# A change to a kernel

A Trainium2 kernel in Tile. Each change is traced through the code before it is run; then its result is given, and at the end why.

## The inputs

From the reference program:

~~~python
D_MODEL = 1024
BATCH = 1
SEQ = 512
DEPTH = 2
N_MEM = 256
HEAD_DIM = 64
MIX_WIDTH = 3 * D_MODEL // 4
MIX_HEADS = MIX_WIDTH // HEAD_DIM
MEM_HEADS = 4
MEM_WIDTH = MEM_HEADS * HEAD_DIM
NSA_KV_GROUPS = 4
NSA_GROUP_SIZE = MIX_HEADS // NSA_KV_GROUPS
KV_WIDTH = NSA_KV_GROUPS * HEAD_DIM
CMP_BLOCK = 32
CMP_STRIDE = 16
CMP_HIDDEN = 2 * HEAD_DIM
SEL_BLOCK = 64
SEL_TOPN = 16
WINDOW = 512
NSA_Q_BLOCK = 64
FORCE_SCORE = 1.0e4
NSA_IN = MIX_WIDTH + 6 * KV_WIDTH + 3 * MIX_HEADS + MEM_WIDTH
DECAY_LORA = 64
ICLR_LORA = 64
GATE_LORA = 160
RW_SHIFT = 3 * MIX_WIDTH + DECAY_LORA + ICLR_LORA + GATE_LORA
RW_IN = RW_SHIFT + MEM_WIDTH
GN_EPS = 64e-5
FFN_HIDDEN = -(-8 * D_MODEL // (3 * 256)) * 256
N_NSA = (DEPTH + 1) // 2
N_RWKV = DEPTH // 2
RMS_EPS = 1e-6
NEG_INF = -1e30
DEPTH_2 = 1
MEM_LEN = 256
D_MIX = D_MODEL
SSD_DIM = D_MIX // 2
SSD_HEAD_DIM = 64
SSD_HEADS = SSD_DIM // SSD_HEAD_DIM
SSD_GROUPS = 2
SSD_STATE = 64
CONV_K = 4
CHUNK = 128
SB_HEAD_DIM = 64
def setup_inputs(seed=0):
    out = dict(first_inputs(seed))
    for name, value in second_inputs(seed + 1).items():
        if name != "x":
            out[name + "_2"] = value
    return out
def setup_inputs(seed=0):
    import zlib
    import numpy as np
    out = dict(_drawn_inputs(seed))
    spreads = {}
    factors = {'norm_mem': 7.57,
     'rw_w2': 8.0,
     'rw_k_k': 2.924,
     'rw_lnx_b': 5.107,
     'norm_mix_g_2': 2.809,
     'conv_b_2': 4.397,
     'ssd_norm_g_2': 6.049,
     'sb_norm_g_2': 5.12,
     'norm_xa_g_2': 8.0,
     'norm_mem_g_2': 8.0,
     'norm_ff_g_2': 10.319,
     'final_g_2': 8.081}
    for name, (base, spread) in spreads.items():
        noise = np.random.default_rng([zlib.crc32(name.encode()), seed]).standard_normal(out[name].shape)
        drawn = base * np.exp(spread * noise) if base else spread * noise
        out[name] = __import__('jax').numpy.asarray(drawn.astype(out[name].dtype))
    for name, factor in factors.items():
        out[name] = (out[name] * factor).astype(out[name].dtype)
    return out
~~~

## The kernel

This version passes the check below. Parts that the changes do not touch are left out, as marked.

~~~python
from contextlib import ExitStack
import numpy as np
import concourse.bass as bass
import concourse.tile as tile
from concourse import mybir
from concourse._compat import with_exitstack
F32 = mybir.dt.float32
F32R = mybir.dt.float32r
AF = mybir.ActivationFunctionType
ALU = mybir.AluOpType
AX = mybir.AxisListType
PSUM = bass.MemoryType.PSUM
S = 512
D = 1024
KD = D // 128
FH = 2816
N_MEM = 256
# ... lines 18 to 25 left out
    return np.asarray(s, dtype=np.float32)
def head_order():
    return [(2 * gp + half) * 3 + r for gp in range(2) for r in range(3) for half in range(2)]
class Pack:
# ... lines 30 to 33 left out
    def dram(self, shape, make):
        name = f"in_{self.n}_dram"
        self.n += 1
        t = self.nc.dram_tensor(name, list(shape), F32, kind="ExternalInput").ap()
        self.jobs.append((name, tuple(shape), make))
        return t
    def arrays(self, inputs):
        out = {}
        for name, shape, make in self.jobs:
            a = np.ascontiguousarray(make(inputs))
            assert a.shape == shape and a.dtype == np.float32, (name, a.shape, shape, a.dtype)
            out[name] = a
        return out
class Kern:
    def __init__(self, ctx, tc, pack, out):
        self.ctx, self.tc, self.nc, self.pack, self.out = ctx, tc, tc.nc, pack, out
        ent = ctx.enter_context
        self.cp = ent(tc.tile_pool(name="consts", bufs=1))
        self.wp = ent(tc.tile_pool(name="weights", bufs=2))
        self.tp = ent(tc.tile_pool(name="tiles", bufs=1))
        self.sp = ent(tc.tile_pool(name="small", bufs=4))
# ... lines 55 to 61 stand in the diff
        return f"{s}_{self.count}"
    def t(self, tag, shape=(128, S), dtype=F32):
        return self.tp.tile(list(shape), dtype, name=self.uid(tag), tag=tag, bufs=self.bufs[tag])
    def small(self, shape, tag, bufs=4):
        pool = self.sp if tag in ("rcol", "rbc") else self.php
        return pool.tile(list(shape), F32, name=self.uid(tag), tag=tag, bufs=bufs)
    def ph(self, shape, tag, bufs=1, dtype=F32):
        return self.php.tile(list(shape), dtype, name=self.uid(tag), tag=tag, bufs=bufs)
    def const(self, shape):
        return self.cp.tile(list(shape), F32, name=self.uid("c"))
    def psum(self, tag="g", shape=(128, S)):
        if tag in ("g", "n"):
            return self.pp.tile(list(shape), F32, name=self.uid(tag), tag=tag, bufs={"g": 2, "n": 1}[tag])
        return self.phs.tile(list(shape), F32, name=self.uid(tag), tag=tag, bufs=self.phs_bufs[tag])
    def load_const(self, array):
        array = np.ascontiguousarray(array, np.float32)
        t = self.ph(array.shape, self.uid("const"))
        self.nc.gpsimd.dma_start(t, self.pack.dram(array.shape, lambda inputs: array))
        return t
    def load_vecs(self, specs):
        total = sum(n for _, n, _ in specs)
        t = self.const((128, total))
        fs = [f for _, _, f in specs]
        self.nc.scalar.dma_start(t, self.pack.dram((128, total), lambda inputs: np.concatenate(
            [f(inputs) for f in fs], axis=1)))
        at = 0
        self.v = {}
        for name, n, _ in specs:
            self.v[name] = t[:, at:at + n]
            at += n
    def stream(self, specs):
        nc = self.nc
        groups, cur = [], []
        for s in specs:
            if cur and sum(c[1] * c[2] for c in cur) + s[1] * s[2] > 2048:
                groups.append(cur)
                cur = []
            cur.append(s)
        if cur:
            groups.append(cur)
        for gr in groups:
            size = sum(c[1] * c[2] for c in gr)
            def make(inputs, gr=gr):
                parts = []
                for f, nk, ncol in gr:
                    a = f(inputs)
                    assert a.shape == (nk * 128, ncol), (a.shape, nk, ncol)
                    parts.append(a.reshape(nk, 128, ncol).transpose(1, 0, 2).reshape(128, nk * ncol))
                return np.concatenate(parts, axis=1)
            raw = self.wp.tile([128, 2048], F32, name=self.uid("wr"), tag="wr")
            nc.sync.dma_start(raw[:, :size], self.pack.dram((128, size), make))
            at = 0
            for _, nk, ncol in gr:
                n = nk * ncol
                hi = self.wp.tile([128, 1024], F32R, name=self.uid("wh"), tag="wh")
                lo = self.wp.tile([128, 1024], F32R, name=self.uid("wl"), tag="wl")
                r = raw[:, at:at + n]
                nc.scalar.activation(hi[:, :n], r, AF.Copy)
                nc.vector.tensor_tensor(lo[:, :n], r, hi[:, :n].bitcast(F32), op=ALU.subtract)
                at += n
                yield (hi[:, :n].rearrange("p (k c) -> p k c", k=nk),
                       lo[:, :n].rearrange("p (k c) -> p k c", k=nk))
    def mm3(self, out, a, b, start, stop):
        mm = self.nc.tensor.matmul
        mm(out, a[0], b[0], start=start, stop=False, skip_group_check=True)
        mm(out, a[0], b[1], start=False, stop=False, skip_group_check=True)
        mm(out, a[1], b[0], start=False, stop=stop, skip_group_check=True)
    def gemm(self, ws, count, xs, evac, n=S):
        nk = len(xs)
        for i in range(count):
            w = next(ws)
            ps = self.psum("g", (128, n))
            for k in range(nk):
                self.mm3(ps, (w[0][:, k, :], w[1][:, k, :]), xs[k], k == 0, k == nk - 1)
            evac(i, ps)
    def gemm_tok(self, ws, xs, evac, tag):
        pss = [self.psum("g" if i < 2 else tag) for i in range(4)]
        for k0 in range(0, KD, 2):
            w = next(ws)
            for i in range(4):
                tok = slice(i * 128, i * 128 + 128)
                for k in range(2):
                    x = xs[k0 + k]
                    self.mm3(pss[i], (x[0][:, tok], x[1][:, tok]), (w[0][:, k, :], w[1][:, k, :]),
# ... lines 146 to 148 left out
    def split(self, src, g=None, n=S, tag="h", dst=None):
        nc = self.nc
        hi, lo = dst or (self.t(tag, (128, n), F32R), self.t(tag, (128, n), F32R))
        if g is None:
            nc.scalar.activation(hi, src, AF.Copy)
            nc.vector.tensor_tensor(lo, src, hi.bitcast(F32), op=ALU.subtract)
        else:
            nc.scalar.activation(hi, src, AF.Copy, scale=g)
            nc.vector.scalar_tensor_tensor(lo, src, g, hi.bitcast(F32), op0=ALU.mult, op1=ALU.subtract)
        return hi, lo
    def sumsq(self, acc, k, src, n=S):
        nc = self.nc
        if k == 0:
            nc.scalar.activation(acc, src, AF.Square)
        else:
            sq = self.t("tmp", (128, n))
            nc.scalar.activation(sq, src, AF.Square)
            nc.gpsimd.tensor_tensor(acc, acc, sq, op=ALU.add)
    def rstd(self, acc, n, width, eps):
        nc = self.nc
        nt = n // 128
        ps = self.psum("n", (128, nt))
        for i in range(nt):
            nc.tensor.matmul(ps[:, i:i + 1], acc[:, i * 128:(i + 1) * 128], self.ones, start=True, stop=True)
        col = self.small((128, 4), "rcol")
        nc.vector.tensor_scalar(col[:, :nt], ps[:, :nt], 1.0 / width, eps, op0=ALU.mult, op1=ALU.add)
        nc.scalar.activation(col[:, :nt], col[:, :nt], AF.Sqrt)
        nc.vector.reciprocal(col[:, :nt], col[:, :nt])
        pb = self.psum("n", (128, n))
        for i in range(nt):
            nc.tensor.transpose(pb[:, i * 128:(i + 1) * 128], col[:, i:i + 1].to_broadcast([128, 128]), self.ident)
        bc = self.small((128, n), "rbc", 2)
        nc.scalar.activation(bc, pb, AF.Copy)
        return col, bc
    def norm(self, g, eps):
        acc = self.t("tmp")
        xs = [self.split(self.res[k], self.v[g][:, k:k + 1], tag="x") for k in range(KD)]
        for k in range(KD):
            self.sumsq(acc, k, self.res[k])
        return xs, *self.rstd(acc, S, D, eps)
    def mem_kv(self, ws, name, g, eps, heads, hd):
        nc = self.nc
        memT = self.pack.dram((128, KD, N_MEM), lambda I: I[name][0].T.reshape(KD, 128, N_MEM).transpose(1, 0, 2))
        acc = self.t("tmp", (128, N_MEM))
        xs = []
        raw = [self.t("x", (128, 2, N_MEM)) for _ in range(KD // 2)]
        for k in range(0, KD, 2):
            nc.scalar.dma_start(raw[k // 2], memT[:, k:k + 2, :])
        for k in range(KD):
            xs.append(self.split(raw[k // 2][:, k % 2], self.v[g][:, k:k + 1], n=N_MEM))
        for k in range(KD):
            self.sumsq(acc, k, raw[k // 2][:, k % 2], N_MEM)
        col, bc = self.rstd(acc, N_MEM, D, eps)
        kts = []
        def evac(i, ps):
            kt = self.wp.tile([128, N_MEM], F32, name=self.uid("mk"), tag="mk", bufs=4)
            nc.vector.tensor_tensor(kt, ps, bc, op=ALU.mult)
            kts.append(kt)
        self.gemm(ws, heads * hd // 128, xs, evac, n=N_MEM)
        width = heads * hd
        v = self.wp.tile([128, 2, heads, 128], F32, name=self.uid("mv"), tag="mv", bufs=1)
        if hd == 64:
            nc.gpsimd.memset(v, 0.0)
        pss = [self.psum("g", (128, width)) for _ in range(2)]
        nk = 1024 // width
        for k0 in range(0, KD, nk):
            w = next(ws)
            for i in range(2):
                for k in range(nk):
                    x = xs[k0 + k]
                    tok = slice(i * 128, (i + 1) * 128)
                    self.mm3(pss[i], (x[0][:, tok], x[1][:, tok]), (w[0][:, k, :], w[1][:, k, :]),
                             k0 + k == 0, k0 + k == KD - 1)
        for i in range(2):
            ps = pss[i].rearrange("p (h d) -> p h d", h=heads)
            if hd == 64:
                for half in range(2):
                    nc.scalar.activation(v[:, i, half::2, half * 64:half * 64 + 64], ps[:, half::2, :], AF.Copy,
                                         scale=col[:, i:i + 1])
            else:
                nc.scalar.activation(v[:, i], ps, AF.Copy, scale=col[:, i:i + 1])
        return kts, v
    def mem_kv_specs(self, fk, fv, width):
        specs = [(lambda I, c=c: fk(I)[:, c:c + 128], KD, 128) for c in range(0, width, 128)]
        nk = 1024 // width
        return specs + [(lambda I, k0=k0: fv(I)[k0 * 128:(k0 + nk) * 128], nk, width) for k0 in range(0, KD, nk)]
    def mem_attention(self, qs, kts, v, heads, hd, scale, ts, tp):
# ... lines 236 to 238 left out
        def scores(n):
            m, half = divmod(n, per)
            rows = slice(half * hd, half * hd + hd)
# ... lines 242 to 283 left out
    def nsa(self):
        nc = self.nc
        mm = nc.tensor.matmul
        kts, v = self.mem_kv(self.stream(self.mem_kv_specs(
            lambda I: I["w_mem_kv"][0][:, :256], lambda I: I["w_mem_kv"][0][:, 256:], 256)),
            "mem", "norm_mem_0", 1e-6, 4, 64)
        xs, col, bc = self.norm("norm1_0", 1e-6)
# ... lines 291 to 301 left out
        specs = [spec_cols(np.arange(base[n] + 128 * i, base[n] + 128 * i + 128)) for n in ("kc", "vc") for i in range(2)]
# ... lines 303 to 309 left out
        wo_specs = []
        perm = np.concatenate([heads_cols(order), np.arange(768, 1024)])
        for rows in (np.concatenate([perm[:384], perm[768:]]), perm[384:768]):
            for j in range(KD):
                wo_specs.append((lambda I, rows=rows, j=j: I["w_o"][0][rows, j * 128:(j + 1) * 128], len(rows) // 128, 128))
        ws = self.stream(specs)
        wo = self.stream(wo_specs)
# ... lines 317 to 336 left out
        for b in range(2):
# ... lines 338 to 342 left out
            def evac(i, ps):
                for half in range(2):
                    rows = slice(half * 64, half * 64 + 64)
# ... lines 346 to 351 left out
            ph = self.psum("pt", (128, 5, 31))
            for j in range(16):
                mm(ph, w1[:, j * 128:(j + 1) * 128], dup[:, :, 2 * j:2 * j + 481:16], start=(j == 0), stop=(j == 15))
            pb = self.small((128, 1), "posb")
# ... lines 356 to 376 left out
        gates = self.ph((128, 4, 36), "gates")
# ... lines 378 to 400 left out
        def evac_k(i, ps):
# ... lines 402 to 404 left out
            for half in range(2):
                rows = slice(half * 64, half * 64 + 64)
# ... lines 407 to 413 left out
        def evac_q(m, ps):
            q = q32[m] = self.t("tmp")
            nc.vector.scalar_tensor_tensor(q, ps, 0.125, bc, op0=ALU.mult, op1=ALU.mult)
            for half in range(2):
                rows, other = slice(half * 64, half * 64 + 64), slice(64 - half * 64, 128 - half * 64)
# ... lines 419 to 447 left out
        qm = []
        def evac_qm(i, ps):
# ... lines 450 to 453 left out
        mix, po, bias = {}, {}, {}
        def scores(n):
            m, half, b = n // 4, n // 2 % 2, n % 2
            gp, g = m // 3, 2 * (m // 3) + half
            rows = slice(half * 64, half * 64 + 64)
# ... lines 459 to 475 left out
        def values(n, pts, z):
# ... lines 477 to 485 left out
            for js in ((0,), (1,), (2, 3)):
# ... lines 487 to 495 left out
                for j in js:
                    n_ = S - 128 * j
                    mm(po[m][:, 128 * j:], vt[:, j, b * 4 + 2 * gp + half, :], t[:, where[j]:where[j] + n_],
                       start=False, stop=(n % 4 == 3 and j == 3), skip_group_check=True)
            if n % 4 == 3:
                mix[m] = self.split(po[m])
        nxt = scores(0)
        cross = self.mem_attention(qm, kts, v, 4, 64, 0.125, "s", "pt")
# ... lines 504 to 508 left out
        self.gemm(wo, KD, [mix[0], mix[1], mix[2]] + cross, self.add_res)
        self.gemm(wo, KD, [mix[3], mix[4], mix[5]], self.add_res)
    def rwkv(self):
        nc = self.nc
        mm = nc.tensor.matmul
        decay = float(np.exp(-0.5))
        W = lambda I: I["rw_w_in"][0]
        kts, mv = self.mem_kv(self.stream(self.mem_kv_specs(
            lambda I: I["w_mem_kv"][1][:, :256], lambda I: I["w_mem_kv"][1][:, 256:], 256)),
            "mem", "norm_mem_1", 1e-6, 4, 64)
        xs, col, bc = self.norm("norm1_1", 1e-6)
        def spec_cols(c0, n=128):
            def f(I):
                a = np.zeros((D, 128), np.float32)
                a[:, :n] = W(I)[:, c0:c0 + n]
                return a
            return (f, KD, 128)
        specs = [spec_cols(2304), spec_cols(2432), spec_cols(2560, 32)]
# ... lines 527 to 538 stand in the diff
        causal = self.load_const(np.where(own, sl < tl, sl <= tl))
        off1 = self.load_const((s_ // 32 == t_ // 32) & (s_ // 16 < t_ // 16))
        off2 = self.load_const(own & (s_ // 32 < t_ // 32))
        bd = self.load_const(own)
        headsel = self.load_const(sh == np.arange(2)[None, :])
        reset = self.load_const(np.broadcast_to(np.arange(256)[None, :] % 64 != 0, (128, 256)))
        mask16 = self.load_const((s_ // 16 == t_ // 16).reshape(128, 8, 16))
        unit16 = self.load_const(np.broadcast_to((np.arange(128)[:, None] % 16 == np.arange(16)[None, :])[:, None, :],
                                                 (128, 4, 16)))
        la, lg = self.ph((128, 768), "la"), self.ph((128, 2, 768), "lg")
        nc.gpsimd.dma_start(la, self.pack.dram((128, 768), lambda I: np.concatenate([I["rw_w2"][0], I["rw_a2"][0]])))
        nc.gpsimd.dma_start(lg[:, 0], self.pack.dram((128, 768), lambda I: I["rw_g2"][0][:128]))
        nc.gpsimd.dma_start(lg[:32, 1], self.pack.dram((32, 768), lambda I: I["rw_g2"][0][128:]))
        omm = self.ph((128, 21), "omm")
        nc.vector.tensor_scalar(omm, self.v["mu"], -1.0, 1.0, op0=ALU.mult, op1=ALU.add)
        half_w0, half_a0, half_ka, rest_ka = (self.ph((128, 6), n) for n in ("hw0", "ha0", "hka", "rka"))
        nc.vector.tensor_scalar(half_w0, self.v["w0"], 0.5, None, op0=ALU.mult)
        nc.vector.tensor_scalar(half_a0, self.v["a0"], 0.5, None, op0=ALU.mult)
        nc.vector.tensor_scalar(half_ka, self.v["k_a"], 0.5, None, op0=ALU.mult)
        nc.vector.tensor_scalar(rest_ka, self.v["k_a"], -0.5, 1.0, op0=ALU.mult, op1=ALU.add)
        def shifted(ps, c, tag):
            z = self.t("tmp")
            nc.vector.tensor_tensor(z, ps, bc, op=ALU.mult)
            o = self.t(tag)
            nc.scalar.activation(o, z, AF.Copy, scale=omm[:, c:c + 1])
            nc.vector.scalar_tensor_tensor(o[:, 1:], z[:, :S - 1], self.v["mu"][:, c:c + 1], o[:, 1:],
                                           op0=ALU.mult, op1=ALU.add)
            return o
        lora = [self.ph((128, S), "lora%d" % i) for i in range(3)]
        def evac_lora(i, ps):
            o = shifted(ps, 18 + i, "tmp")
            if i == 0:
                nc.scalar.activation(lora[0][:64], o[:64], AF.Tanh)
                nc.scalar.activation(lora[0][64:], o[64:], AF.Copy)
            else:
                nc.scalar.activation(lora[i], o, AF.Tanh, scale=0.5)
                nc.vector.tensor_scalar(lora[i], lora[i], 0.5, 0.5, op0=ALU.mult, op1=ALU.add)
# ... lines 576 to 583 stand in the diff
                nc.scalar.activation(sq, t, AF.Square, scale=self.v["k_k"][:, p:p + 1])
                pn = self.psum("n", (128, 8))
                for j in range(4):
                    mm(pn[:, 2 * j:2 * j + 2], sq[:, j * 128:(j + 1) * 128], headsel, start=True, stop=True)
                nc.vector.tensor_copy(inv[:, p, :], pn)
        def evac_qm(i, ps):
            qm.append(self.t("h"))
            nc.vector.tensor_tensor(qm[i], ps, bc, op=ALU.mult)
        def invert(ps_):
# ... lines 593 to 601 stand in the diff
        E1 = self.ph((128, 4, 65), "E1")
        nc.gpsimd.memset(E1[:, :, 0:1], 1.0)
        c4 = lambda t: t.rearrange("p (c x) -> p c x", x=64)
        wide = lambda t: t[:, None, :].to_broadcast([128, 4, 128])
        AR, et, bon, st = {}, {}, {}, {}
        Ys, mix = {}, {}
        def elementwise(n):
            p, q = divmod(n, 2)
            B, K, V = BKV[q]
            pc, cols = slice(128 * p, 128 * p + 128), slice(256 * q, 256 * q + 256)
            r, k, v = (rkv[p, i][:, cols] for i in range(3))
            vec = lambda t: t[:, p:p + 1]
            two = lambda: self.t("tmp", (128, 2, 256))
            alt = lambda: self.small((128, 2, 256), "rbc", 2)
            t1, t2, t3 = (alt(), alt(), two()) if n % 2 else (two(), two(), two())
            sg, L, a, kk, e2, k2 = t1[:, 0], t1[:, 1], t2[:, 0], t2[:, 1], t3[:, 0], t3[:, 1]
            ps = self.psum("g", (128, 256))
            mm(ps, la[:64, pc], lora[0][:64, cols], start=True, stop=True)
            nc.scalar.activation(sg, ps, AF.Tanh, scale=0.5, bias=vec(half_w0))
            nc.vector.tensor_scalar(sg, sg, 0.5, 0.5, op0=ALU.mult, op1=ALU.add)
            nc.vector.tensor_tensor_scan(L, reset, sg, 0.0, op0=ALU.mult, op1=ALU.add)
            nc.scalar.activation(E1[:, :, 1:], c4(L), AF.Exp, scale=-decay)
            nc.scalar.activation(e2, L, AF.Exp, scale=decay)
            ps = self.psum("g", (128, 256))
            mm(ps, la[64:, pc], lora[0][64:, cols], start=True, stop=True)
            nc.scalar.activation(a, ps, AF.Tanh, scale=0.5, bias=vec(half_a0))
            invw = kk.rearrange("p (h d) -> p h d", h=4)
            nc.gpsimd.tensor_copy(invw, inv[:, p, 4 * q:4 * q + 4, None].to_broadcast([128, 4, 64]))
            pb = self.psum("g", (128, 256))
            for i in range(2):
                nc.tensor.transpose(pb[:, i * 128:(i + 1) * 128], invw[:, 2 * i:2 * i + 2].rearrange("p h d -> p (h d)"),
                                    self.ident)
            nc.vector.scalar_tensor_tensor(kk, k, vec(self.v["k_k"]), pb, op0=ALU.mult, op1=ALU.mult)
            nc.vector.tensor_scalar(k2, a, vec(half_ka), vec(rest_ka), op0=ALU.mult, op1=ALU.add)
            nc.vector.tensor_tensor(k2, k2, k, op=ALU.mult)
            nc.vector.scalar_tensor_tensor(a, a, 1.0, kk, op0=ALU.add, op1=ALU.mult)
            A = AR[n] = self.ph((128, 4, 128), "AR", 4)
            e = et[n] = self.small((128, 4), "et")
            nc.vector.tensor_copy(e, E1[:, :, 64])
            for h in range(2):
                rows = slice(64 * h, 64 * h + 64)
                own_, other = slice(64 * h, 64 * h + 64), slice(64 - 64 * h, 128 - 64 * h)
                nc.vector.scalar_tensor_tensor(A[rows, :, own_], c4(kk[rows]), -1.0, E1[rows, :, 0:64],
                                               op0=ALU.mult, op1=ALU.mult)
                nc.vector.scalar_tensor_tensor(B[rows, :, own_], c4(a[rows]), 0.5, c4(e2[rows]),
                                               op0=ALU.mult, op1=ALU.mult)
                nc.gpsimd.tensor_tensor(K[rows, :, own_], c4(k2[rows]), c4(e2[rows]), op=ALU.mult)
                nc.vector.tensor_tensor(A[rows, :, other], c4(r[rows]), E1[rows, :, 1:], op=ALU.mult)
                nc.scalar.activation(V[rows, :, own_], c4(v[rows]), AF.Copy)
            nc.vector.scalar_tensor_tensor(sg, r, vec(self.v["r_k"]), k2, op0=ALU.mult, op1=ALU.mult)
            ps = self.psum("g", (128, 256))
            mm(ps, bd, sg, start=True, stop=True)
# ... lines 654 to 660 stand in the diff
                if rhs is None:
                    nc.tensor.transpose(ps[:, i], lhsT[:, i], self.ident)
                else:
                    mm(ps[:, i], lhsT[:, i], rhs[:, i], start=True, stop=True)
            return ps
# ... lines 666 to 677 stand in the diff
            d1 = self.dp.tile([8, 1024], F32, name=self.uid("d1"), tag="d1")
            xr = self.wp.tile([128, 1024], F32, name=self.uid("xr"), tag="wr")
# ... lines 680 to 686 stand in the diff
            nc.gpsimd.tensor_copy(acc, unit16)
            with self.tc.high_priority(offset=1000):
                for t in range(16):
                    if t:
                        nc.vector.tensor_tensor(acc[:, :, :t], e16[:, :, :t], xv[:, :, :t, t], op=ALU.mult)
                    nc.vector.tensor_reduce(e16[:, :, t], acc[:, :, :t + 1], axis=AX.X, op=ALU.add)
# ... lines 693 to 707 stand in the diff
            nc.vector.tensor_tensor(E, pe, E, op=ALU.add)
            nc.any.tensor_copy(Z, prod(X2, T))
            nc.vector.tensor_tensor(E, prod(Z, E), E, op=ALU.add)
            return E
        def chain(n, E):
            p, q = divmod(n, 2)
            MR, NR, Bt, Kt, Vt = forms[n]
            if q == 0:
                Ys[p] = self.ph((128, 8, 64), "Y", 2)
            Y = Ys[p]
            for i in range(4):
# ... lines 719 to 721 left out
                mm(wy, NR[:, i], Vt[:, i], start=True, stop=False, skip_group_check=True)
                if c:
                    mm(wy, AR[n][:, i], st[p], start=False, stop=False, skip_group_check=True)
                w, us = self.ph((128, 128), "W", 2), self.ph((128, 128), "U", 2)
                nc.vector.tensor_tensor(w, wy, bd, op=ALU.mult)
                mm(pu, E[:, i], w, start=False, stop=True, skip_group_check=True)
                nc.any.tensor_copy(us, pu)
                if c < 7:
                    pst = self.psum("p", (128, 128))
                    mm(pst, Kt[:, i], Vt[:, i], start=True, stop=False)
                    mm(pst, Bt[:, i], us, start=False, stop=True)
                    new = self.ph((128, 128), "S", 2)
                    if c == 0:
                        nc.vector.tensor_scalar(new, pst, et[n][:, i:i + 1], None, op0=ALU.mult)
                    else:
                        es = self.ph((128, 128), "eS", 2)
                        nc.gpsimd.tensor_scalar(es, st[p], et[n][:, i:i + 1], None, op0=ALU.mult)
                        nc.vector.scalar_tensor_tensor(new, pst, et[n][:, i:i + 1], es, op0=ALU.mult, op1=ALU.add)
                    st[p] = new
                mm(wy, MR[:, i], us, start=False, stop=True, skip_group_check=True)
                nc.any.tensor_copy(Y[64:, c, :], wy[64:, :64])
                nc.any.tensor_copy(Y[:64, c, :], wy[:64, 64:])
        def final(p):
            Y = Ys[p]
            mean, var = self.small((128, 8), "gnm"), self.small((128, 8), "gnv")
            b64 = lambda t_: t_[:, :, None].to_broadcast([128, 8, 64])
# ... lines 748 to 754 stand in the diff
            nc.scalar.activation(var, var, AF.Sqrt)
            nc.vector.reciprocal(var, var)
            nc.vector.tensor_tensor(Y, Y, b64(var), op=ALU.mult)
            o8, o = ysq, ysq.rearrange("p c x -> p (c x)")
            for q in range(2):
                ps = self.psum("b", (64, 4, 128))
                for i in range(4):
                    nc.tensor.transpose(ps[:, i], Y[:, 4 * q + i, :], self.ident)
                for h in range(2):
                    nc.any.tensor_copy(o8[64 * h:64 * h + 64, 4 * q:4 * q + 4, :], ps[:, :, 64 - 64 * h:128 - 64 * h])
            nc.scalar.activation(o, o, AF.Identity, scale=self.v["lnx_w"][:, p:p + 1], bias=self.v["lnx_b"][:, p:p + 1])
            nc.gpsimd.tensor_tensor(o, o, bon[p], op=ALU.add)
            pc = slice(128 * p, 128 * p + 128)
            ps = self.psum("g")
# ... lines 769 to 781 stand in the diff
                diag[n + 2] = diagonal(n + 2)
            chain(n, ready[n])
            if n < 11:
# ... lines 785 to 793 stand in the diff
        xs, col, bc = self.norm("norm_mix", 1e-5)
        W = lambda I: I["w_in_2"][0]
        q0 = 1288
        def cols_(c0):
# ... lines 798 to 800 left out
        def dt_cols(I):
            a = np.zeros((D, 128), np.float32)
            a[:, 0:8] = a[:, 32:40] = W(I)[:, 1280:1288]
            return a
        specs = toks(q0 + 1024) + [cols_(512 + 128 * i) for i in (4, 5, 0, 1, 2, 3)] + toks(0) + [(dt_cols, KD, 128)]
        for m in range(4):
            specs += [cols_(q0 + 512 * j + 128 * m) for j in range(2)]
        ws = self.stream(specs)
        wo = self.stream([(lambda I, j=j, k=k: I["w_out_2"][0][k * 512:k * 512 + 512, j * 128:(j + 1) * 128], 4, 128)
                          for k in range(2) for j in range(KD)])
        s_, t_ = np.arange(128)[:, None], np.arange(128)[None, :]
# ... lines 812 to 815 left out
        dskip = self.ph((128, S), "dskip")
        nc.gpsimd.dma_start(dskip, self.pack.dram((128, S), lambda I: np.broadcast_to(
            np.repeat(I["d_skip_2"][0], 64), (128, S))))
        vt = self.ph((128, 4, 8, 128), "vt")
        nc.gpsimd.memset(vt, 0.0)
        def evac_v(i, ps):
            pr = ps.rearrange("p (h d) -> p h d", h=8)
            for half in range(2):
                nc.scalar.activation(vt[:, i, half::2, half * 64:half * 64 + 64], pr[:, half::2, :], AF.Copy,
                                     scale=col[:, i:i + 1])
        self.gemm_tok(ws, xs, evac_v, "s")
        conv = {}
        def evac_conv(n, ps):
            i = (4, 5, 0, 1, 2, 3)[n]
            x = self.t("tmp")
            y = conv[i] = self.t("h")
            nc.vector.tensor_tensor(x, ps, bc, op=ALU.mult)
            cw = lambda k: self.v["conv_w"][:, 6 * k + i:6 * k + i + 1]
            nc.scalar.activation(y, x, AF.Identity, scale=cw(3), bias=self.v["conv_b"][:, i:i + 1])
            for sh in (1, 2, 3):
                nc.vector.scalar_tensor_tensor(y[:, sh:], x[:, :S - sh], cw(3 - sh), y[:, sh:], op0=ALU.mult, op1=ALU.add)
# ... lines 837 to 870 left out
        def stick(m, half):
            q, k = qk[m, 0], qk[m, 1]
            rows = slice(half * 64, half * 64 + 64)
# ... lines 874 to 904 left out
        st = [self.ph((128, S), "st%d" % i) for i in range(2)]
# ... lines 906 to 909 left out
        def ssd(c):
# ... lines 911 to 946 left out
            if c < 3:
# ... lines 948 to 952 left out
                pb = self.psum("d", (128, 128))
# ... lines 954 to 974 left out
            sq = self.t("x")
# ... lines 976 to 1005 left out
        acc = self.t("tmp")
        for m in range(4):
            self.sumsq(acc, m, osb[m])
        _, obc = self.rstd(acc, S, 512, 1e-5)
# ... lines 1010 to 1014 left out
    def cross(self):
        nc = self.nc
        kts, v = self.mem_kv(self.stream(self.mem_kv_specs(
            lambda I: I["w_xk_2"][0], lambda I: I["w_xv_2"][0], 512)), "mem_2", "norm_mem2", 1e-5, 4, 128)
        xs, _, bc = self.norm("norm_xa", 1e-5)
        specs = [(lambda I, j=j: I["w_xq_2"][0][:, j * 128:j * 128 + 128], KD, 128) for j in range(4)]
        specs += [(lambda I, j=j: I["w_xo_2"][0][:, j * 128:j * 128 + 128], 4, 128) for j in range(KD)]
        ws = self.stream(specs)
# ... lines 1023 to 1029 left out
    def mlp(self):
        nc = self.nc
        xs, _, bc = self.norm("norm_ff", 1e-5)
        specs = []
# ... lines 1034 to 1038 left out
        ws = self.stream(specs)
# ... lines 1040 to 1048 left out
    def scale_res(self, g, eps, out=None):
        nc = self.nc
        acc = self.t("tmp")
        for k in range(KD):
            self.sumsq(acc, k, self.res[k])
        _, bc = self.rstd(acc, S, D, eps)
# ... lines 1055 to 1057 left out
    def swiglu(self, layer):
        nc = self.nc
        xs, _, bc = self.norm(f"norm2_{layer}", 1e-6)
        parts = [(0, 8), (8, 8), (16, 6)]
        specs = []
# ... lines 1063 to 1069 left out
        ws = self.stream(specs)
# ... lines 1071 to 1084 left out
    def add_res(self, j, ps):
        self.nc.vector.tensor_tensor(self.res[j], ps, self.res[j], op=ALU.add)
    def setup(self):
        nc = self.nc
        cols = lambda a: np.asarray(a).reshape(-1, 128).T
        specs = []
        for i in range(2):
            for nm in ("norm1", "norm2", "norm_mem"):
                specs.append((f"{nm}_{i}", KD, lambda I, nm=nm, i=i: cols(I[nm][i])))
        order = head_order()
        def gate_b(I):
            a = np.zeros((128, 1), np.float32)
            a[:36, 0] = np.concatenate([I["nsa_gate_b"][0][12 * b + np.array(order)] for b in range(3)])
            return a
        specs.append(("gate_b", 1, gate_b))
# ... lines 1100 to 1103 left out
        specs.append(("mu", 21, mu))
        for nm in ("w0", "a0", "k_k", "k_a", "r_k", "lnx_w", "lnx_b"):
            specs.append((nm, 6, lambda I, nm=nm: cols(I["rw_" + nm][0])))
        for nm, src in (("final_norm", "final_norm"), ("norm_mix", "norm_mix_g_2"), ("norm_xa", "norm_xa_g_2"),
                        ("norm_mem2", "norm_mem_g_2"), ("norm_ff", "norm_ff_g_2"), ("final_g", "final_g_2")):
            specs.append((nm, KD, lambda I, src=src: cols(I[src])))
        specs.append(("ssd_g", 4, lambda I: cols(I["ssd_norm_g_2"][0])))
        specs.append(("sb_g", 4, lambda I: cols(I["sb_norm_g_2"][0])))
        specs.append(("conv_w", 24, lambda I: cols(I["conv_w_2"][0])))
        specs.append(("conv_b", 6, lambda I: cols(I["conv_b_2"][0])))
        def at(rows, key):
            def f(I):
                a = np.zeros((128, 1), np.float32)
                for r in rows:
# ... lines 1118 to 1120 left out
        specs.append(("dt_bias", 1, at((0, 32), "dt_bias_2")))
        specs.append(("a_log", 1, at((32,), "a_log_2")))
        specs.append(("a_sign", 1, lambda I: np.where(np.arange(128)[:, None] < 32, 1.0, -1.0).astype(np.float32)))
        self.load_vecs(specs)
        self.ident = self.load_const(np.eye(128))
        self.ones = self.const((128, 1))
        nc.vector.memset(self.ones, 1.0)
# ... lines 1128 to 1134 stand in the diff
        for k in range(KD):
            self.nc.sync.dma_start(self.out[:, k, :], self.res[k])
def body(ctx, tc, pack, out, stages=None):
    K = Kern(ctx, tc, pack, out)
    run = lambda s: stages is None or s in stages
    K.setup()
    def phase(name, f, **bufs):
        if run(name):
            with tc.tile_pool(name=name, bufs=1) as K.php, \
                    tc.tile_pool(name=name + "_psum", bufs=1, space=PSUM) as K.phs:
                K.phs_bufs = bufs
                f()
    phase("nsa", K.nsa, s=3, pt=2)
    if run("ffn0"):
        K.swiglu(0)
    phase("rwkv", K.rwkv, b=2, c=2, p=1)
    if run("ffn1"):
        K.swiglu(1)
    if run("fn"):
        K.scale_res("final_norm", 1e-6)
    phase("hybrid", K.hybrid, s=3, d=2)
    phase("xa", K.cross, s=3, pt=2)
    if run("mlp"):
        K.mlp()
    if run("out"):
        K.scale_res("final_g", 1e-5)
    K.finish()
# ... lines 1162 to 1164 left out
def kernel(**inputs):
# ... lines 1166 to 1169 left out
    out = nc.dram_tensor("out_0_dram", [128, KD, S], F32, kind="ExternalOutput").ap()
# ... lines 1171 to 1175 left out
    return np.ascontiguousarray(got.transpose(1, 0, 2).reshape(1, D, S).transpose(0, 2, 1))
~~~

## The check

Each version is built for the chip and then run in the instruction-level simulator with its race detector on. The run must end, and the outputs must be finite and agree with the reference within bounds. A version can fail by a data race, a semaphore race, a deadlock, NaN or inf, wrong values, a read of memory that it has not written, or a refusal by the build. The simulator fills memory that was never written with NaN and refuses most reads of bytes that still belong to an earlier tile. Tile gives a tile its slot at its first write; tiles of one tag take their slots in the order in which the code first writes them, while other ready work may be reordered; a deadlock over slots is found when the kernel is built. The race detector takes semaphore waits and drains, with what follows from them, as order. Queue order serves between TensorE's matmuls and transposes, except in the row-tile case below; on another engine it does not order a compute instruction's write after an earlier compute instruction's read, whatever the distance. It also counts as data races, when nothing orders them, two engines on one PSUM bank and 32-partition quadrant, reads included; two matmuls from different row tiles of one tiling mode into one bank and quadrant; and two Pool instructions in which different Q7 cores both read or both write the same 16 partitions, the cores being counted from each operand's start partition. A wait on an engine's compute instruction covers its earlier compute instructions. Most reads of SBUF or PSUM bytes last written under another tensor's name are refused, padding included.

## Change 1, to the kernel above

~~~diff
--- before.py
+++ after.py
@@ -55,7 +55,7 @@
         self.dp = ent(tc.tile_pool(name="scratch", bufs=2, space=bass.MemoryType.DRAM))
         self.pp = ent(tc.tile_pool(name="psum", bufs=1, space=PSUM))
         self.php = self.cp
-        self.bufs = {"x": 16, "h": 24, "tmp": 4}
+        self.bufs = {"x": 16, "h": 24, "tmp": 4, "res": 8}
         self.count = 0
     def uid(self, s):
         self.count += 1
@@ -527,12 +527,17 @@
         for p in range(6):
             specs += [spec_cols(768 * j + 128 * p) for j in range(3)]
         specs += [spec_cols(2592), spec_cols(2720)]
-        wo_specs = []
-        for rows in (np.concatenate([np.arange(384), np.arange(768, 1024)]), np.arange(384, 768)):
+        for rows in (np.concatenate([np.arange(384), np.arange(768, 1024)]), np.arange(384, 640)):
             for j in range(KD):
-                wo_specs.append((lambda I, rows=rows, j=j: I["w_o"][1][rows, j * 128:(j + 1) * 128], len(rows) // 128, 128))
+                specs.append((lambda I, rows=rows, j=j: I["w_o"][1][rows, j * 128:(j + 1) * 128], len(rows) // 128, 128))
+        specs.append((lambda I: I["w_o"][1][640:768].reshape(128, KD, 128).transpose(1, 0, 2).reshape(D, 128), KD, 128))
         ws = self.stream(specs)
-        wo = self.stream(wo_specs)
+        PLACE = {n: "h" if n < 7 or n > 9 else "x" for n in range(12)}
+        PLACE_BK = {n: "res" if n < 9 else "x" for n in range(12)}
+        KEYS_AT, QM_AT, CROSS_AT, RES_AT, WO_AT = {0: 3, 2: 4, 4: 5}, 5, 6, 8, 9
+        saved = self.dp.tile([128, KD, S], F32, name=self.uid("saved"), tag="saved", bufs=1)
+        for k in range(KD):
+            nc.sync.dma_start(saved[:, k], self.res[k])
         s_, t_ = np.arange(128)[:, None], np.arange(128)[None, :]
         sh, th, sl, tl = s_ // 64, t_ // 64, s_ % 64, t_ % 64
         own = sh == th
@@ -576,8 +581,7 @@
         self.gemm(ws, 3, xs, evac_lora)
         rkv, qm = {}, []
         inv = self.ph((128, 6, 8), "inv")
-        def evac_rkv(n, ps):
-            p, i = divmod(n, 3)
+        def evac_rkv(p, i, ps):
             t = rkv[p, i] = shifted(ps, 6 * i + p, "h")
             if i == 1:
                 sq = self.t("tmp")
@@ -593,9 +597,9 @@
             nc.scalar.activation(inv[:, ps_], inv[:, ps_], AF.Sqrt)
             nc.vector.tensor_scalar(inv[:, ps_], inv[:, ps_], 1e-12, None, op0=ALU.max)
             nc.vector.reciprocal(inv[:, ps_], inv[:, ps_])
-        self.gemm(ws, 18, xs, evac_rkv)
-        self.gemm(ws, 2, xs, evac_qm)
-        invert(slice(0, 6))
+        def keys(p):
+            self.gemm(ws, 3, xs, lambda i, ps: evac_rkv(p, i, ps))
+            invert(p)
         BKV = [[self.ph((128, 4, 128), n + str(i)) for n in "BKV"] for i in range(2)]
         for t in BKV[0] + BKV[1]:
             nc.gpsimd.memset(t, 0.0)
@@ -654,7 +658,7 @@
             if q == 0:
                 bon[p] = self.ph((128, S), "bon", 3)
             nc.vector.tensor_tensor(bon[p][:, cols], ps, v, op=ALU.mult)
-        x4 = lambda: self.t("x", (128, 4, 128))
+        x4 = lambda n: self.t(PLACE[n], (128, 4, 128))
         def prod(lhsT, rhs, tag="b"):
             ps = self.psum(tag, (128, 4, 128))
             for i in range(4):
@@ -666,12 +670,11 @@
         forms = {}
         def diagonal(n):
             B, K, V = BKV[n % 2]
-            MR, NR, Vt = x4(), x4(), x4()
-            tag = ("wh", "wl")[n % 2]
-            BK = self.wp.tile([128, 2, 4, 128], F32, name=self.uid("bk"), tag=tag)
-            forms[n] = MR, NR, BK[:, 0], BK[:, 1], Vt
+            MR, NR, Vt = x4(n), x4(n), x4(n)
+            Bt, Kt = (self.t(PLACE_BK[n], (128, 4, 128)) for _ in range(2))
+            forms[n] = MR, NR, Bt, Kt, Vt
             nc.vector.tensor_tensor(MR, prod(B, AR[n], "n"), wide(causal), op=ALU.mult)
-            blk, xc = self.t("x", (128, 4, 8, 16)), self.ph((128, 4, 16), "xc")
+            blk, xc = self.t(PLACE[n], (128, 4, 8, 16)), self.ph((128, 4, 16), "xc")
             nc.gpsimd.tensor_tensor(blk, MR.rearrange("p c (b t) -> p c b t", b=8),
                                     mask16[:, None, :, :].to_broadcast([128, 4, 8, 16]), op=ALU.mult)
             nc.vector.tensor_reduce(xc, blk.rearrange("p c b t -> p c t b"), axis=AX.X, op=ALU.add)
@@ -680,7 +683,7 @@
             nc.sync.dma_start(d1.rearrange("b (j x) -> (b j) x", j=16), xc.rearrange("p c t -> p (c t)"))
             nc.sync.dma_start(xr, d1[:, None, :].to_broadcast([8, 16, 1024]))
             nc.vector.tensor_tensor(NR, prod(K, AR[n], "n"), wide(causal), op=ALU.mult)
-            for src, dst in ((B, BK[:, 0]), (K, BK[:, 1]), (V, Vt)):
+            for src, dst in ((B, Bt), (K, Kt), (V, Vt)):
                 nc.any.tensor_copy(dst, prod(src, None, "n"))
             xv = xr.rearrange("p (j c t) -> p c j t", j=16, c=4)
             e16, acc = self.ph((128, 4, 16), "e16", 2), self.ph((128, 4, 16), "t16", 2)
@@ -693,15 +696,15 @@
             return e16
         def blocks(n, e16):
             MR = forms[n][0]
-            E, T, Z = x4(), x4(), x4()
+            E, T, Z = x4(n), x4(n), x4(n)
             nc.vector.tensor_tensor(E.rearrange("p c (b t) -> p c b t", b=8),
                                     e16[:, :, None, :].to_broadcast([128, 4, 8, 16]),
                                     mask16[:, None, :, :].to_broadcast([128, 4, 8, 16]), op=ALU.mult)
-            X1 = x4()
+            X1 = x4(n)
             nc.gpsimd.tensor_tensor(X1, MR, wide(off1), op=ALU.mult)
             nc.any.tensor_copy(T, prod(E, None))
             nc.any.tensor_copy(Z, prod(X1, T))
-            X2 = x4()
+            X2 = x4(n)
             nc.gpsimd.tensor_tensor(X2, MR, wide(off2), op=ALU.mult)
             pt, pe = prod(E, Z), prod(Z, E)
             nc.vector.tensor_tensor(T, pt, T, op=ALU.add)
@@ -748,7 +751,7 @@
             nc.vector.tensor_reduce(mean, Y, axis=AX.X, op=ALU.add)
             nc.vector.tensor_scalar(mean, mean, 1.0 / 64, None, op0=ALU.mult)
             nc.vector.tensor_tensor(Y, Y, b64(mean), op=ALU.subtract)
-            ysq = self.ph((128, 8, 64), "fin")
+            ysq = self.t("h", (128, 8, 64))
             nc.scalar.activation(ysq, Y, AF.Square)
             nc.vector.tensor_reduce(var, ysq, axis=AX.X, op=ALU.add)
             nc.vector.tensor_scalar(var, var, 1.0 / 64, 64e-5, op0=ALU.mult, op1=ALU.add)
@@ -769,13 +772,17 @@
             mm(ps, lg[:, 0, pc], lora[1], start=True, stop=False)
             mm(ps, lg[:32, 1, pc], lora[2][:32], start=False, stop=True)
             nc.vector.tensor_tensor(o, ps, o, op=ALU.mult)
-            mix[p] = self.split(o)
+            mix[p] = o
+        def output(count, mixes):
+            self.gemm(ws, count, [self.split(m) if not isinstance(m, tuple) else m for m in mixes], self.add_res)
+        keys(0)
         elementwise(0)
         diag = {0: diagonal(0)}
-        cross = self.mem_attention(qm, kts, mv, 4, 64, 0.125, "b", "c")
+        keys(1)
         elementwise(1)
         diag[1] = diagonal(1)
         ready = {0: blocks(0, diag[0])}
+        keys(2)
         for n in range(12):
             if n < 10:
                 elementwise(n + 2)
@@ -785,9 +792,26 @@
                 ready[n + 1] = blocks(n + 1, diag[n + 1])
             if n and n % 2 == 0:
                 final(n // 2 - 1)
+            if n in KEYS_AT:
+                keys(KEYS_AT[n])
+            if n == QM_AT:
+                self.gemm(ws, 2, xs, evac_qm)
+            if n == CROSS_AT:
+                cross = self.mem_attention(qm, kts, mv, 4, 64, 0.125, "b", "c")
+            if n == RES_AT:
+                self.res = [self.t("res") for _ in range(KD)]
+                for k in range(KD):
+                    nc.sync.dma_start(self.res[k], saved[:, k])
+            if n == WO_AT:
+                output(KD, [mix[0], mix[1], mix[2]] + cross)
+        output(KD, [mix[3], mix[4]])
         final(5)
-        self.gemm(wo, KD, [mix[0], mix[1], mix[2]] + cross, self.add_res)
-        self.gemm(wo, KD, [mix[3], mix[4], mix[5]], self.add_res)
+        hi, lo = self.split(mix[5])
+        w = next(ws)
+        for j in range(KD):
+            ps = self.psum("g")
+            self.mm3(ps, (w[0][:, j], w[1][:, j]), (hi, lo), True, True)
+            self.add_res(j, ps)
     def hybrid(self):
         nc = self.nc
         mm = nc.tensor.matmul
@@ -1128,7 +1152,7 @@
         xT = self.pack.dram((128, KD, S), lambda I: I["x"][0].T.reshape(KD, 128, S).transpose(1, 0, 2))
         self.res = []
         for k in range(KD):
-            r = self.const((128, S))
+            r = self.t("res")
             nc.gpsimd.dma_start(r, xT[:, k, :])
             self.res.append(r)
     def finish(self):
~~~

### Trace

1. The diff, hunk by hunk.
 - `self.bufs` gains tag `res` with 8 slots in the `tiles` pool.
 - The two `wo_specs` lists of rwkv join `specs`, so one stream `ws` serves what `ws` and `wo` served. The last 128 rows of `w_o` become one [1024,128] spec. Tables `PLACE`, `PLACE_BK` and the `*_AT` numbers are added. `saved` is a DRAM tile [128, 8, 512] filled from `self.res`.
 - `evac_rkv(p, i, ps)` gets explicit indices, and `keys(p)` does three gemm steps and `invert(p)`.
 - `x4(n)` takes tag `h` or `x`. `Bt`, `Kt` leave `wh`/`wl` for `res` or `x`. `blk` follows `PLACE[n]`.
 - `blocks` uses `x4(n)`, and `ysq` moves from `fin` to `h`.
 - `mix[p]` stays unsplit until `output`, and `mix[5]` until the split behind `final(5)`. The main loop interleaves keys, qm, attention, the reload of `res` and the first output gemm. The last output uses one [8,128] weight tile.
 - In `setup` the residual tiles come from `self.t("res")`.

2. Space. Eight residual tiles of 2048 bytes leave `consts` and eight of the same size enter `tiles`; `fin` (2048 bytes) is gone. The footprint does not grow, so no sum is needed.

3. Shapes of the new specs. The first output half has rows 384 + 256 = 640, five k-tiles, matching three mixes plus the two tiles of `cross` that the old call also passed. The second has 384..639, 256 rows, two k-tiles, matching `[mix[3], mix[4]]`. The last spec reshapes [128, 1024] to [128, 8, 128], transposes to [8, 128, 128] and flattens to [1024, 128]; `stream` turns that back into partition = input row, k = output block. So `w[0][:, j]` is output block j, which is right. `invert(p)` with an integer gives `inv[:, p]`, a legal [128, 8] view, written by `evac_rkv(p, 1, ...)` just before.

4. `res` lifetime. `saved` is written by DMA after `norm` has read the residuals, and Tile tracks both. The slots then serve `Bt`, `Kt` for n = 0..8, two at a time with at most three forms alive, 6 of 8. At n = 8 `chain(8)` comes before the reload, and form 9 sits in `x`, so eight slots come free. Later phases read the rebound `self.res`. This place closes on that count.

5. `h` lifetime, 24 slots. End of n = 0: rkv for p = 1, 2, 3 are 9, forms 1 and 2 are 6, E1 is 1, total 16. During `diagonal(2)`: rkv for p = 1, 2 are 6, with forms 0, 1, 2 at 9, E0 and `blk`, total 17. End of n = 4: rkv p = 3, 4, 5 are 9, forms 5 and 6 are 6, E5, mix[0] and mix[1], total 18. In `blocks(6)` at n = 5: rkv p = 4, 5 are 6, form 6 is 3, five working tiles, two mixes, total 16. No shortage shows up to this point.

6. `x` lifetime, 16 slots. `norm` calls `self.split(..., tag="x")` eight times, two tiles each: 16 tiles, all slots. Their readers are the lora gemm, `keys(0..5)` and `self.gemm(ws, 2, xs, evac_qm)`. Each gemm step uses every one of the eight `xs` pairs, so none is released before the second qm step. The four `raw` tiles of `mem_kv` precede them and are over.
 Which is the first new `x` tile? `PLACE = {n: "h" if n < 7 or n > 9 else "x"}` makes it n = 7. `diagonal(n + 2)` runs it in trip n = 5.

7. Trip n = 5 in code order: `elementwise(7)`, `diagonal(7)`, `chain(5)`, `blocks(6)`, `keys` (5 is not in `KEYS_AT`), then `if n == QM_AT` with `QM_AT` 5. So `MR, NR, Vt` and `blk` of form 7 ask for `x` slots before the qm gemm stands in the code. Is that alone fatal? Not by itself: other ready work may be reordered, and the qm matmuls could go ahead while MR waits. They use psum `g`, `bc`, `h` tiles and weights. Psum `n`, held by `prod(B, AR[7], "n")`, is not among them. The remaining question is the weight tiles.

8. Weight groups. `stream` closes a group above 2048 columns, and every early spec is 8 × 128 = 1024, so groups are pairs. Lora specs are 0, 1, 2; rkv are 3..20; qm are 21 and 22. Group [20, 21] is loaded in `keys(5)` at n = 4, so spec 21 needs no new raw tile. Spec 22 opens a group: 1024 + 640 = 1664, another 640 would be 2304, so it is [22, 23]. Its `raw` has tag `wr` and is first written by the DMA in the second `next(ws)` of the qm gemm, at the end of trip 5.

9. Who else writes tag `wr`? `diagonal` has `xr = self.wp.tile([128, 1024], F32, ..., tag="wr")`, first written by `nc.sync.dma_start(xr, d1...)`. In trip 5 that is `xr(7)`, ahead of the raw tile of group [22, 23]. Its data come from `d1`, which comes from `xc`, which is reduced from `blk(7)`, which is made from `MR(7)`. Both `MR(7)` and `blk(7)` are `x` tiles.

10. The chain closes:
 - `MR(7)` and `blk(7)` need `x` slots.
 - An `x` slot needs the release of an `xs` tile, hence the matmuls of spec 22.
 - Those need `raw` of [22, 23] in tag `wr`.
 - Its first write comes after the first write of `xr(7)`, since tiles of one tag are first written in code order. A free `wr` slot does not help.
 - `xr(7)` needs `blk(7)`.
 Could some `xs` tile be free earlier? No: step i = 1 of the qm gemm reads all 16. Could spec 22 be prefetched? The generator creates `raw` only when asked, and nothing asks before the end of trip 5.

11. Remaining places. `cross` at n = 6 and `output` at n = 9 lie after the blocked point. The per-quadrant writes of `elementwise` are unchanged. The release of `wh`/`wl` by the diagonal removes one such coupling, but `wr` keeps its own.

12. Weighing. Shapes, the residual reload and the `h` counts hold. The cycle through tags `x` and `wr` in trip 5 depends on no timing and exists on every schedule that keeps the first-write order in a tag. It would be met when the kernel is built, before any value or race could be observed. The forecast is a slot deadlock.

Verdict before the run: it deadlocks (chance of passing: 5 in 100).

### Result

The version deadlocked.

~~~text
DeadlockException: Deadlock detected!
Tile p_1364_6653 (needed by I-6654, InstMatmult from kernel.py::734) is waiting for a slot of tag 'p' of pool 'rwkv_psum' (bufs=1); all of that tag's slots are held by p_1359_6637.
Tile c_1367_6663 (needed by I-6664, InstMatmult from kernel.py::725) is waiting for a slot of tag 'c' of pool 'rwkv_psum' (bufs=2); all of that tag's slots are held by c_1356_6630, c_1361_6645.
Tile t16_1433_6942 (needed by I-6943, InstTensorCopy from kernel.py::690) is waiting for a slot of tag 't16' of pool 'rwkv' (bufs=2); all of that tag's slots are held by t16_1299_6321, t16_1354_6596.
Tile e16_1353_6595 (needed by I-6598, InstTensorReduce from kernel.py::695) is waiting for a slot of tag 'e16' of pool 'rwkv' (bufs=2); all of that tag's slots are held by e16_1254_6088, e16_1298_6320.
Tile rbc_1276_6240 (needed by I-6252, InstTensorCopy from kernel.py::633) is waiting for a slot of tag 'rbc' of pool 'small' (bufs=2); all of that tag's slots are held by rbc_1159_5719, rbc_1275_6239.
If the tiles on a line above must be live at the same time, raise bufs= for their tag or give some of them another tag.
  line 1196, in kernel: with tile.TileContext(nc) as tc:
~~~

## Trying a fix

The message's root is not the trace's cycle. `rbc_1275` and `rbc_1276` are `t1` and `t2` of `elementwise(1)`, whose two `alt()` calls need both `rbc` slots; line 633 writes into `t2`. `rbc_1159` is `bc` from `norm`, kept live by `keys(2)` to `keys(5)` and `evac_qm`. Moving the `keys` and qm gemms behind odd `elementwise` calls thus makes three tiles live for two slots. `diagonal(1)` and `blocks(0)` stall behind it, so `e16_1254` and the `c` and `p` tiles stay held. A repair must keep `bc` outside `rbc`; a phase tile costs the 2048 bytes that `fin` returned, where `bufs=3` would charge every phase. Steps 7 to 10 describe a second slot cycle, through `x` and `wr`; putting the qm gemm ahead of `diagonal(7)` breaks it, hence `QM_AT` 4.

~~~diff
--- before.py
+++ after.py
@@ -517,5 +517,7 @@
             lambda I: I["w_mem_kv"][1][:, :256], lambda I: I["w_mem_kv"][1][:, 256:], 256)),
             "mem", "norm_mem_1", 1e-6, 4, 64)
-        xs, col, bc = self.norm("norm1_1", 1e-6)
+        xs, col, bc_norm = self.norm("norm1_1", 1e-6)
+        bc = self.ph((128, S), "bck")
+        nc.vector.tensor_copy(bc, bc_norm)
         def spec_cols(c0, n=128):
             def f(I):
@@ -535,5 +537,5 @@
         PLACE = {n: "h" if n < 7 or n > 9 else "x" for n in range(12)}
         PLACE_BK = {n: "res" if n < 9 else "x" for n in range(12)}
-        KEYS_AT, QM_AT, CROSS_AT, RES_AT, WO_AT = {0: 3, 2: 4, 4: 5}, 5, 6, 8, 9
+        KEYS_AT, QM_AT, CROSS_AT, RES_AT, WO_AT = {0: 3, 2: 4, 4: 5}, 4, 6, 8, 9
         saved = self.dp.tile([128, KD, S], F32, name=self.uid("saved"), tag="saved", bufs=1)
         for k in range(KD):
~~~

After the copy `rbc` holds only `t1` and `t2`. With qm at the end of trip 4 all sixteen `xs` tiles end before `diagonal(7)`; counted in code order, `x` then peaks at 13 of 16. The two qm tiles raise `h` to 20 of 24, and `res` needs 6 of 8. One half-used raw tile plus `xr` fits `wr`. The new tile takes the place of `fin`. The unprinted tiles of `mem_attention` and a race in the new interleaving remain the risks. Chance of passing: 82 in 100.

The patched version passed the check.

The run confirms that the two edits together suffice in the simulator, with no data race; the patched version was not run on a chip. They cure the fault. The try's "A repair must keep `bc` outside `rbc`" is too strict: the third slot that it names would also seat `bc`, `t1` and `t2`, if the space allows. Neither edit was run alone, so the move of `QM_AT` rests on the trace's argument. Given up: 2048 bytes for `bck`, and the qm gemm's place in trip 5, which is now in trip 4.

## Why change 1 failed

The deciding rule is the check's: tiles of one tag are first written in code order. The transpose into `pb`, a `g` tile, reads `invw` in `t2`, while the `g` tiles of `keys(2)` to `keys(5)` and qm, whose evacuations release `bc`, are first written after `pb`. That closes the cycle. In the passing kernel every gemm that reads `bc` stood before `elementwise(0)`, so both `rbc` slots could come free.

On a chip. The build stops while the instructions are being ordered, so no program exists and nothing reaches a chip.

The trace in hindsight. The deadlock was foreseen, but from a cause that the build did not reach. Steps 6 to 10 decided it with the `x`/`wr` cycle of trip 5; the message names neither tag, and the build was stuck at `elementwise(1)`.

Step 7 lists `bc` and then says "The remaining question is the weight tiles": false, since `bc` holds one of 2 `rbc` slots and `elementwise(1)` asks for two more.

Step 12 says of the cycle through `x` and `wr` that "It would be met when the kernel is built": the `rbc` cycle is met first.

Step 1 calls rows 640:768 "The last 128 rows of `w_o`": false, since the first output half also reads rows 768 to 1023. It also speaks of two `wo_specs` lists where the code fills one. Neither slip decided the forecast.

The recounts of `h` (16, 17, 18, 16), `res` (6 of 8) and the group 1664 hold. The trip 5 cycle follows from the code but was not run alone; the patched version lacks it, having `QM_AT` 4. No deciding step rested on left-out lines.

To carry over. When readers of a tile are moved behind work that needs slots of the same tag, count that tile against the other tiles of its tag up to its new last read, including tiles from helpers such as `alt`. A shortage is fatal where those readers wait, through data or through the order of first writes in some tag, for the work that lacks the slot.
